# A change to a kernel

A Trainium2 kernel in raw Bass. Each change is traced through the code before it is run; then its result is given, and at the end why.

## The inputs

From the reference program:

~~~python
D_MODEL = 1024
BATCH = 1
SEQ = 256
DEPTH = 1
CHUNK = 64
POOL_GROUPS = 4
POOL_WINDOWS = (2, 4, 8, 16)
POOL_WIDTH = D_MODEL // 2
POOL_GROUP_DIM = POOL_WIDTH // POOL_GROUPS
SB_HEAD_DIM = 64
SB_HEADS = D_MODEL // 128
SB_WIDTH = SB_HEADS * SB_HEAD_DIM
SB_BLOCK = 128
MEM_LEN = 256
X_HEADS = 4
X_HEAD_DIM = D_MODEL // 16
X_WIDTH = X_HEADS * X_HEAD_DIM
N_BRANCHES = 3
D_FF = -(-8 * D_MODEL // (3 * 256)) * 256
RMS_EPS = 1e-6
IN_WIDTH = POOL_WIDTH + 3 * SB_WIDTH + X_WIDTH + N_BRANCHES * D_MODEL
HEAD_DIM = 64
MOBA_HEADS = 8
MOBA_BLOCK = 256
MOBA_TOPK = 3
DSA_HEADS = 8
DSA_MAX_TOPK = 256
IDX_HEADS = 8
IDX_DIM = 64
N_GROUPS = 4
EXPERTS_PER_GROUP = 8
N_EXPERTS = N_GROUPS * EXPERTS_PER_GROUP
EXPERT_TOPK = 2
EXPERT_FF = 512
DISPATCH_BLOCK = 256
Q_CHUNK = 128
ROPE_THETA = 10000.0
NEG = -1e30
MOBA_WIDTH = MOBA_HEADS * HEAD_DIM
DSA_WIDTH = DSA_HEADS * HEAD_DIM
IDX_SCALE = (IDX_HEADS * IDX_DIM) ** -0.5
IN_COLS = sum(IN_SIZES)
def setup_inputs(seed=0):
    out = dict(first_inputs(seed))
    for name, value in second_inputs(seed + 1).items():
        if name != "x":
            out[name + "_2"] = value
    return out
def setup_inputs(seed=0):
    import zlib
    import numpy as np
    out = dict(_drawn_inputs(seed))
    spreads = {}
    factors = {'pool_scale': 2.792,
     'norm_mem': 6.942,
     'norm_ffn_post': 3.063,
     'g_mix_2': 4.26,
     'g_ffn_2': 4.033,
     'b_group_2': 8.0,
     'b_expert_2': 16.01,
     'g_final_2': 8.093}
    for name, (base, spread) in spreads.items():
        noise = np.random.default_rng([zlib.crc32(name.encode()), seed]).standard_normal(out[name].shape)
        drawn = base * np.exp(spread * noise) if base else spread * noise
        out[name] = __import__('jax').numpy.asarray(drawn.astype(out[name].dtype))
    for name, factor in factors.items():
        out[name] = (out[name] * factor).astype(out[name].dtype)
    return out
~~~

## The kernel

This version passes the check below. Parts that the changes do not touch are left out, as marked.

~~~python
import numpy as np
import concourse.bass as bass
from concourse import mybir
F32 = mybir.dt.float32
F32R = mybir.dt.float32r
I32 = mybir.dt.int32
ACT = mybir.ActivationFunctionType
ALU = mybir.AluOpType
AX = mybir.AxisListType
P = 128
T = 256
TB = T // P
D = 1024
KC = D // P
DH = 64
# ... lines 16 to 18 left out
UNIT = 2048
UC = 256
EPS = 1e-6
NEG = -1e30
# ... lines 23 to 25 left out
GROUPS, PER_GROUP = 4, 8
EXPERTS = GROUPS * PER_GROUP
EFF = 512
SLOTS = 32
CHOICE_WARM = 15
QUAD = 4
WINDOWS = (2, 4, 8, 16)
# ... lines 33 to 40 stand in the diff
def make_table():
    t = np.zeros((P, TABLE_W), np.float32)
    def put(name, value):
        a, b = TABLE[name]
        t[:, a:b] = value
# ... lines 46 to 49 left out
    rot = np.zeros((P, P), np.float32)
    for p in range(P):
        if p % DH < DH // 2:
            rot[p + DH // 2, p] = -1.0
# ... lines 54 to 60 stand in the diff
    put("cos", np.tile(np.cos(ang), (1, 2)))
    put("sin", np.tile(np.sin(ang), (1, 2)))
    put("slot", np.arange(SLOTS)[None, :])
    put("rev", EXPERTS - np.arange(EXPERTS)[None, :])
# ... lines 65 to 67 left out
def make_windows():
    b = np.zeros((P, len(WINDOWS), CAUSAL), np.float32)
    for g, w in enumerate(WINDOWS):
        full = np.zeros((T, T), np.float32)
        for t in range(T):
            lo = max(t + 1 - w, 0)
# ... lines 74 to 78 left out
def unit_plan(a):
    units = []
    def add(name, w, c0, kc=KC, cols=UC, k0=0, **more):
        src = w[k0 * P:(k0 + kc) * P, c0:c0 + cols].rearrange("(c p) n -> p c n", p=P)
        units.append(dict(name=name, src=[(0, cols, src)], kc=kc, cols=cols, **more))
# ... lines 84 to 105 left out
    def add_down(i):
        src = down[i * UC:(i + 1) * UC, :].rearrange("(c p) n -> p c n", p=P)
        units.append(dict(name="down", src=[(0, D, src)], kc=2, cols=D, form="F", i=i))
# ... lines 109 to 115 left out
    src = w2.rearrange("(c p) n -> p c n", p=P)
    units.append(dict(name="kiwi", kc=KC, cols=136, form="K",
                      src=[(0, DH, src[:, :, 3584:3584 + DH]), (DH, 136, src[:, :, 3584:3656])]))
# ... lines 119 to 133 left out
ROPED = ("kiwi", "qi", "kb", "qb", "ka", "qa")
EXP_AND_LN = 6
BY_VECTOR = ("merge", "u", "out", "out2", "q", "k", "xq")
BY_HALF = ()
# ... lines 138 to 234 left out
def layers_kernel(nc, a, table, windows, out):
    units = unit_plan(a)
# ... lines 237 to 241 left out
    at = base
    def put(name, shape, dt):
        nonlocal at
        t = nc.alloc_sbuf_tensor_at(name, shape, dt, offset=at)
        at += -(-4 * int(np.prod(shape[1:])) // 32) * 32
        return t
# ... lines 248 to 259 left out
    o_hi = put("o_hi", [P, 10, T], F32R)
    o_lo = put("o_lo", [P, 10, T], F32R)
    o_end = at
    h_at = at
# ... lines 264 to 273 stand in the diff
    w_route = put("w_route", [P, KC, 36], F32)
    b_route = put("b_route", [P, 36], F32)
    softmax = put("softmax", [P, 16], F32)
    index_w = put("index_w", [P, TB, 8], F32)
    best8 = put("best8", [P, TB, 8], F32)
    passes_i = put("passes_i", [P, 1], I32)
# ... lines 280 to 286 stand in the diff
    where = temp_at
    def temp(name, shape, dt=F32, at_=None):
        nonlocal where
        if at_ is None:
            at_ = where
            where += 4 * int(np.prod(shape[1:]))
            assert where <= temp_end, name
# ... lines 294 to 299 stand in the diff
    k1 = temp("k1", [P, 4, T])
    v1 = temp("v1", [P, TB, 512])
# ... lines 302 to 319 left out
    where = heads_end
# ... lines 321 to 333 left out
    even_w3 = nc.alloc_sbuf_tensor_at("even_w3", [P, KC, EFF], F32, offset=x_at)
    sum_hi2 = nc.alloc_sbuf_tensor_at("sum_hi2", [P, KC, T], F32R, offset=arena_at + 6 * SLOT_B)
    sum_lo2 = nc.alloc_sbuf_tensor_at("sum_lo2", [P, KC, T], F32R, offset=arena_at + 7 * SLOT_B)
    extra_w1 = nc.alloc_sbuf_tensor_at("extra_w1", [P, KC, EFF], F32, offset=o_at)
# ... lines 338 to 344 stand in the diff
    def moe(name, shape, dt=F32, where=None):
        nonlocal mo
        size = -(-4 * int(np.prod(shape[1:])) // 32) * 32
        if where is None:
            where = mo
            mo += size
        assert mo <= split_end, name
        return nc.alloc_sbuf_tensor_at(name, shape, dt, offset=where)
# ... lines 353 to 362 left out
    chosen = moe("chosen", [P, TB, EXPERTS])
# ... lines 364 to 374 left out
    ps = nc.alloc_psum_tensor("ps", [P, 8, 512], F32)
    bank_of, banks_of, bank_before = {}, {}, {}
# ... lines 377 to 390 left out
        bank_of[u], banks_of[u], bank_before[u] = banks[0], banks, [last_in.get(bank) for bank in banks]
        for i, bank in enumerate(banks):
# ... lines 393 to 399 left out
    rope_of = {u: r for r, u in enumerate(u for u, x in enumerate(units) if x["name"] in ROPED)}
# ... lines 401 to 407 left out
    def sem(name):
        return nc.alloc_semaphore(name)
# ... lines 410 to 416 left out
    out_act, out_dve = sem("unit_out_act"), sem("unit_out_dve")
    in_mem, in_rows, in_ident, in_table, in_win, in_mix = (
        sem(f"in_{n}") for n in ("mem", "rows", "ident", "table", "windows", "mix"))
# ... lines 420 to 434 left out
    two_sum, pool_sum, dve_sum = sem("two_branch_sum"), sem("pool_merge_sum"), sem("dve_merge_sum")
    hg_ready, route_T, route_out = sem("hg_ready"), sem("route_T"), sem("route_out")
# ... lines 437 to 448 stand in the diff
    in_route, count_done = sem("in_route"), sem("count_done")
    logit_done, route_sel, rank_done, passes_ready = (sem(n) for n in ("logit_done", "route_sel", "rank_done",
# ... lines 451 to 467 left out
    fin_ready = [sem("final_ready0"), sem("final_ready1")]
    def landings(u):
# ... lines 470 to 481 stand in the diff
            eng.wait_ge(out_act, outs(u, False))
    def kind(k):
        return "sb" if k < 8 else "x" if k < 12 else "moba" if k < 20 else "dsa"
# ... lines 485 to 496 left out
    def piece_ended(eng, m):
        u = piece_list[m][0]
        if m + 1 < len(piece_list) and piece_list[m + 1][0] == u:
            eng.wait_ge(piece_done, m + 1 - sum(v < u for v in piece_at))
        else:
            eng.wait_ge(unit_done, u + 1)
# ... lines 503 to 522 left out
    def _(sp):
        def load(u):
# ... lines 525 to 528 left out
            for c0, c1, src in units[u]["src"]:
                sp.dma_start(dst[:, :, c0:c1], src).then_inc(landed[u % 3], 16)
        for tb in range(TB):
            sp.dma_start(h[:, tb, :], a["x"][0, P * tb:P * tb + P, :]).then_inc(in_x[tb], 16)
        for u in range(2):
            dst = ring[:, u, :].rearrange("p (c n) -> p c n", c=KC // 2)
            for half, landing in enumerate((half_in[u], landed[u])):
                part = slice(2 * half, 2 * half + 2)
                sp.dma_start(dst[:, part, :], units[u]["src"][0][2][:, part, :]).then_inc(landing, 16)
# ... lines 538 to 544 left out
        with sp.Fori(2, NF - 1) as i:
            addresses = [sp.snap(i * UC), sp.snap(i * UC + FF), sp.snap(i * 2 - 2)]
            freed = [sp.snap(i * 3 + (S2 - 3 + j - 2)) for j in range(3)]
            for j in range(3):
                s = (S2 + j) % 3
                sp.wait_ge(lo_ready, freed[j])
                if j < 2:
                    dst = ring[:, s, :].rearrange("p (c n) -> p c n", c=KC)
                    src = up_v[:, :, bass.ds(addresses[j], UC)]
                else:
                    dst = ring[:, s, :].rearrange("p (c n) -> p c n", c=2)
                    src = down_v[:, bass.ds(addresses[j], 2), :]
# ... lines 557 to 560 left out
        def expert_load(e, places, which, landing):
            src = sources[which][:, bass.ds(e, 1), :, :].rearrange("p e c n -> p (e c) n")
            sp.dma_start(places[which], src).then_inc(landing, 16)
        def half_load(which, half):
            n = (KC, KC, 4)[which] // 2
            part = slice(n * half, n * half + n)
# ... lines 567 to 609 left out
        for which in range(3):
# ... lines 611 to 616 left out
        for which in (1, 2):
            expert_load(6, third_w, which, in_third3[which])
        for which in range(3):
# ... lines 620 to 641 left out
    def _(pool):
# ... lines 643 to 650 left out
        def inverse_root_by_block(n):
            event = post_event[n]
            for tb in range(TB):
# ... lines 654 to 666 stand in the diff
            pool.wait_ge(piece_out, m + 1)
            nc.gpsimd.tensor_tensor(total, total, part, ALU.add).then_inc(ended, 1)
# ... lines 669 to 695 left out
    def _(pe):
        mm = nc.tensor.matmul
# ... lines 698 to 701 left out
        def unit(u):
            x = units[u]
            kc, cols, s = x["kc"], x["cols"], u % 3
            hi = w_hi[:, s, 0:kc * cols].rearrange("p (c n) -> p c n", c=kc)
            lo = w_lo[:, s, 0:kc * cols].rearrange("p (c n) -> p c n", c=kc)
# ... lines 707 to 713 left out
            for before in bank_before[u]:
                if before is not None:
                    wait_out(pe, *before)
# ... lines 717 to 720 left out
            dense(x, bank_of[u], hi, lo, part_ready).then_inc(unit_done, 1)
# ... lines 722 to 779 left out
        def dense(x, bank, hi, lo, part_ready=None):
# ... lines 781 to 825 left out
        def triple(i):
            for j in range(3):
# ... lines 828 to 830 left out
                hi = w_hi[:, s, :].rearrange("p (c n) -> p c n", **shape)
                lo = w_lo[:, s, :].rearrange("p (c n) -> p c n", **shape)
# ... lines 833 to 836 left out
                dense(x, 2 * j, hi, lo).then_inc(unit_done, 1)
        after_norm = (first["p"], first["mk"], first["g"], first["kiwi"])
        def row(n):
            pe.wait_ge(root_done, mean_turn[norm_event[n]])
            for tb in range(TB):
                scale = stat[:, norm_event[n], 6 + tb:7 + tb].to_broadcast([P, P])
                last = mm(ps[:, (6, 6, 7, 2)[n], P * tb:P * tb + P], scale, ident, start=True, stop=True)
# ... lines 844 to 850 stand in the diff
                                           src[:, tb, P * c:P * c + P], ident)
            return last
        def turn_over(src, g):
            turn_block(src, g, 0)
            turn_block(src, g, 1).then_inc(norm_T, 1)
        def norm(n):
            if n == 0:
                pe.wait_ge(ones_ready, 1)
                keep_warm(8, 0)
                pe.wait_ge(in_ident, 16)
                pe.wait_ge(in_pre, 16)
                nc.tensor.transpose(ps[:, 7, 0:8], rows[0:8, :], ident[0:8, 0:8]).then_inc(vec_T, 1)
# ... lines 863 to 872 left out
            else:
# ... lines 874 to 876 left out
                nc.tensor.transpose(ps[:, 7, 0:44], rows[:, :], ident[0:44, 0:44]).then_inc(vec_T, 1)
                for g in range(4):
                    turn_over(mem_tok, g)
        def scores(k, lo):
            q, kk, v, p0 = head_in(k)
            if k >= lo + 2:
                pe.wait_ge(mid_ready, k - 1)
            bank = 4 + k % 2
# ... lines 885 to 894 left out
            last.then_inc(z_done, 1)
        def middle(k, lo):
            pe.wait_ge(mid_ready, k + 1)
            if k >= lo + 2:
# ... lines 899 to 908 stand in the diff
                        last = nc.tensor.transpose(m[:, T * mb + P * tb:T * mb + P * tb + P],
                                                   src[:, T * tb + P * mb:T * tb + P * mb + P], ident)
# ... lines 911 to 913 left out
            last.then_inc(mid_done, 1)
        def values(pair, lo):
            k = pair[1]
            pe.wait_ge(right_ready, k + 1)
            if k >= lo + 4:
                pe.wait_ge(pair_out, k // 2 - 1)
# ... lines 920 to 923 left out
            for (_, _, v, _), o, r in both:
# ... lines 925 to 928 left out
                last.then_inc(o_done, 1)
# ... lines 930 to 941 left out
        for step, *arg in plan:
# ... lines 943 to 964 left out
            elif step == "unit":
                u = arg[0]
                if units[u]["name"] == "merge":
                    if units[u]["b"] == 0:
                        pe.wait_ge(*((pool_out, 1) if u < G0 else (pair_out, 10)))
                    else:
                        pe.wait_ge(pair_out, 6 if u < G0 else 14)
# ... lines 972 to 974 left out
            elif step == "pool_window":
# ... lines 976 to 978 left out
                for g in range(4):
                    dst = ps[:, 6, T * g:T * g + T] if g < 2 else ps[:, 7, T * (g - 2):T * (g - 2) + T]
                    col = slice(P * g, P * g + P)
                    mm(dst, p_tok[:, 0, col], win[:, g, 0:T], start=True, stop=False)
# ... lines 983 to 989 stand in the diff
                    dst = ps[:, 6, T * g:T * g + T] if g < 2 else ps[:, 7, T * (g - 2):T * (g - 2) + T]
                    last = mm(dst, pool_w_sb[:, g, :], mixed[:, g, :], start=True, stop=True)
                last.then_inc(pool_p, 1)
            elif step == "heads":
                s_, m_, v_ = arg
                lo = 0 if max(s_ + m_ + v_) < 12 else 12
# ... lines 996 to 1000 left out
                if 12 in s_:
                    pe.wait_ge(rope_done, N_ROPE)
# ... lines 1003 to 1016 left out
            elif step == "rope":
                r, u = arg
                wait_out(pe, u)
# ... lines 1020 to 1027 stand in the diff
                    p0 = DH * (i % 2)
                    q, kk, bank = qi[p0:p0 + DH, i // 2, :], ki[p0:p0 + DH, :], 4 + i % 2
# ... lines 1030 to 1032 left out
                    mm(ps[:, bank, P:CAUSAL], q[:, P:T], kk, start=True, stop=True).then_inc(ix_z, 1)
# ... lines 1034 to 1045 left out
        route_logits(3)
        keep_warm(CHOICE_WARM, 5)
# ... lines 1048 to 1056 stand in the diff
            if not looped:
                pe.wait_ge(n3_ready, 2)
            pe.wait_ge(hot_part, q * 2 + 2)
            for c in range(KC):
# ... lines 1061 to 1085 left out
            def add_to_tokens(e):
# ... lines 1087 to 1092 left out
                for tb in range(TB):
                    for g in range(4):
                        part = slice(SLOTS * g, SLOTS * g + SLOTS)
# ... lines 1096 to 1136 left out
    def _(act):
        chain = [0]
        fn = nc.scalar.activation
        def link(ins):
            chain[0] += 1
            ins.then_inc(act_chain, 1)
            act.wait_ge(act_chain, chain[0])
# ... lines 1144 to 1150 stand in the diff
            r += n
        act.dma_start(pool_w_sb[:, :, :], a["w_pool_mix"][0].rearrange("g c d -> c g d")).then_inc(in_mix, 16)
# ... lines 1153 to 1157 left out
        def split_one(u):
# ... lines 1159 to 1163 left out
            fn(w_hi[:, u % 3, 0:n], ring[:, u % 3, 0:n], ACT.Copy).then_inc(hi_ready, 1)
        def split_ffn(i, j):
# ... lines 1166 to 1171 left out
            fn(w_hi[:, s, :], ring[:, s, :], ACT.Copy).then_inc(hi_ready, 1)
        tokens = {"p": p_tok, "v": v1, "vb": vb, "va": va}
        def evacuate(u):
            x = units[u]
            name, j = x["name"], x.get("j", 0)
            full = ps[:, bank_of[u], :]
# ... lines 1178 to 1190 left out
            if name == "mk":
                fn(mk[:, 2 * j:2 * j + 2, :].rearrange("p a b -> p (a b)"), full, ACT.Copy).then_inc(out_act, 1)
            elif name == "mv":
                fn(mv[:, :, UC * j:UC * j + UC], full.rearrange("p (a b) -> p a b", a=2), ACT.Copy)\
                    .then_inc(out_act, 1)
# ... lines 1196 to 1207 stand in the diff
            for tb in range(TB):
                ready(tb)
                ins = fn(junk[:, :], src[:, tb, :], ACT.Square, accum_out=stat[:, event, tb:tb + 1])
# ... lines 1211 to 1216 left out
        def split_half(u, half):
            part = slice(UNIT // 2 * half, UNIT // 2 * half + UNIT // 2)
            act.wait_ge((half_in[u], landed[u])[half], 16)
            fn(w_hi[:, u, part], ring[:, u, part], ACT.Copy).then_inc((hi_half, hi_ready)[half], 1)
        def memory_hi(g):
            act.wait_ge(f_ready, g + 1)
            fn(o_hi[:, 2 * g:2 * g + 2, :].rearrange("p a b -> p (a b)"),
               x_f[:, 2 * g:2 * g + 2, :].rearrange("p a b -> p (a b)"), ACT.Copy).then_inc(xh_ready, 1)
        def squares_of_block(n, tb):
            act.wait_ge(h_tok[tb], 4 * (n - 2) + 4)
            ins = fn(junk[:, :], h[:, tb, :], ACT.Square, accum_out=stat[:, norm_event[n], tb:tb + 1])
            link(ins) if tb == 0 else ins.then_inc(sq_done, 1)
# ... lines 1229 to 1242 stand in the diff
                for tb in range(TB):
                    ins = fn(prob_b[s][:, c[tb]:c[tb + 1]], src[:, c[tb]:c[tb + 1]], ACT.Exp,
                             bias=softmax[:, 8 * s + tb:8 * s + tb + 1], scale=scale,
                             accum_out=softmax[:, 8 * s + 2 + tb:8 * s + 3 + tb])
                    link(ins) if tb == 0 else ins.then_inc(exp_done, 1)
        def middle(k):
            if k >= 12:
                act.wait_ge(mid_done, k + 1)
# ... lines 1251 to 1257 stand in the diff
                act.wait_ge(vec_ready, 1)
                for g in range(2):
# ... lines 1260 to 1296 left out
            elif step == "unit":
# ... lines 1298 to 1309 left out
                elif units[u]["name"] == "out2":
                    half = units[u]["p"]
                    for tb in range(TB if units[u]["j"] else 0):
                        part = h[:, tb, 512 * half:512 * half + 512]
# ... lines 1314 to 1324 left out
            elif step == "sigmoid":
                wait_out(act, (first["merge"], second_merge)[arg[0]] - 1)
                g = (gates, gates2)[arg[0]]
                for b, j in arg[1]:
                    part = g[:, 8 * b + 2 * j:8 * b + 2 * j + 2, :].rearrange("p a b -> p (a b)")
                    fn(part, part, ACT.Sigmoid).then_inc(sig_ready, 1)
            elif step == "finish":
                j = arg[0]
                act.wait_ge(sum_T, (0 if used <= G0 else 4) + j + 1)
                fn(chunks_of(x_hi if used <= G0 else sum_hi2, j), in_chunks(2 + j), ACT.Copy).then_inc(sum_hi, 1)
            elif step == "row":
                pass
            elif step == "pool_window":
                act.wait_ge(pool_w, 1)
                for b in range(2):
                    ins = fn(mixed[:, 2 * b:2 * b + 2, :].rearrange("p a b -> p (a b)"), ps[:, 6 + b, :], ACT.Copy)
                    link(ins) if b == 0 else ins.then_inc(pool_mixed, 1)
            elif step == "heads":
                for k in arg[1]:
# ... lines 1344 to 1349 stand in the diff
                    if i >= 2:
                        act.wait_ge(ix_acc, i - 1)
                    fn(score_b[i % 2][:, 0:CAUSAL], ps[:, 4 + i % 2, 0:CAUSAL], ACT.Relu).then_inc(ix_relu, 1)
            elif step == "ffn":
# ... lines 1354 to 1357 left out
                def gate(i, done):
                    take_low(low_g, 0, done, gate_low)
                    act.wait_ge(gate_out, i + 1)
                    fn(silu_g[:, :], silu_g[:, :], ACT.Silu).then_inc(out_act, 1)
# ... lines 1362 to 1384 left out
        def quad_body(q):
            e0 = act.snap(q * QUAD) if not isinstance(q, int) else 0
            act.wait_ge(xg_half, q + 1)
            fn(xg[:, 0:4, :].rearrange("p a b -> p (a b)"), ps[:, 4, :], ACT.Copy).then_inc(xg_part, 1)
            for e in range(QUAD):
                act.wait_ge(e_up, e0 + (e + 1))
                fn(silu_e[:, :], ps[:, 6, 0:P], ACT.Silu).then_inc(e_silu, 1)
                if e == 0:
                    act.wait_ge(gt_done, q + 1)
                    fn(gate_T[:, 0:2, :].rearrange("p a b -> p (a b)"), ps[:, 4, :], ACT.Copy).then_inc(gt_ready, 1)
                act.wait_ge(e_y, e0 + (e + 1))
                fn(y_part[:, e % 2, :], ps[:, 7, 0:UC], ACT.Copy).then_inc(e_yA, 1)
# ... lines 1397 to 1401 left out
        act.wait_ge(comb_done, n_pass * EXPERTS)
# ... lines 1403 to 1411 left out
        fn(n3[:, 0, :], n3[:, 0, :], ACT.Copy, scale=stat[:, last_event, 6:7]).then_inc(fin_ready[0], 1)
    @block.vector
    def _(dve):
        chain = [0]
        v = nc.vector
        def link(ins):
            chain[0] += 1
            ins.then_inc(dve_chain, 1)
            dve.wait_ge(dve_chain, chain[0])
# ... lines 1421 to 1438 left out
        def flat(x):
            return x.rearrange("p a b -> p (a b)")
# ... lines 1441 to 1464 left out
        def split_half(u, half):
            part = slice(UNIT // 2 * half, UNIT // 2 * half + UNIT // 2)
# ... lines 1467 to 1476 left out
        def memory_lo(g):
            dve.wait_ge(xh_ready, 4 + g + 1)
            part = slice(2 * g, 2 * g + 2)
            v.tensor_tensor(flat(o_lo[:, part, :]), flat(x_f[:, part, :]), flat(o_hi[:, part, :]).bitcast(F32),
                            ALU.subtract).then_inc(x_ready, 1)
# ... lines 1482 to 1489 left out
        def add_block(n, tb, *gs):
            dve.wait_ge(post_root, TB * n + tb + 1)
            for g in gs:
                cols = slice(UC * g, UC * g + UC)
                v.scalar_tensor_tensor(h[:, tb, cols], y_tok[:, tb, cols], stat[:, post_event[n], 6 + tb:7 + tb],
                                       h[:, tb, cols], ALU.mult, ALU.add).then_inc(h_tok[tb], 1)
        def low(n, g):
# ... lines 1497 to 1537 left out
        def maxima(k):
            kd, z, s = kind(k), ps[:, 4 + k % 2, :], k % 2
            dve.wait_ge(z_done, k + 1)
            if kd != "sb":
# ... lines 1542 to 1544 left out
                else:
                    hide = const("hide") if kd == "moba" else score[:, :]
                    for tb, (c0, c1) in enumerate(columns):
                        link(v.tensor_tensor_reduce(out=score_b[s][:, c0:c1], in0=z[:, c0:c1],
                                                    in1=hide[:, c0:c1], scale=1.0, scalar=-3e38, op0=ALU.add,
                                                    op1=ALU.max,
# ... lines 1551 to 1556 stand in the diff
            if kind(k) == "sb":
                v.tensor_tensor(expo_b[k % 2][:, 0:CAUSAL], expo_b[k % 2][:, 0:CAUSAL], m[:, 0:CAUSAL],
                                ALU.subtract).then_inc(expo_ready, 1)
            else:
                n = 2 * T if kind(k) == "x" else CAUSAL
                v.tensor_copy(right_b[k % 2][:, 0:n], m[:, 0:n]).then_inc(right_ready, 1)
        def take_pair(k):
            if k % 2:
                o, c = ps[:, (7, 3)[k // 2 % 2], 0:T], pair_slot(k)
                dve.wait_ge(o_done, k + 1)
                link(v.tensor_copy(o_hi[:, c, :], o))
                v.tensor_tensor(o_lo[:, c, :], o, o_hi[:, c, :].bitcast(F32), ALU.subtract).then_inc(pair_out, 1)
        def weights(k):
# ... lines 1570 to 1579 stand in the diff
                for tb in range(TB):
# ... lines 1581 to 1591 stand in the diff
            dve.wait_ge(sig_ready, (4 * (0, 2, 1)[b] if u < G0 else 12 + 4 * b) + j + 1)
            part, total = (flat(g[:, n + 2 * j:n + 2 * j + 2, :]) for n in (8 * b, 0))
            piece_ended(dve, m)
            v.tensor_tensor(part, part, ps[:, m % 2, :], ALU.mult).then_inc(piece_out, 1)
            if b == 1 and j >= 2:
# ... lines 1597 to 1599 left out
                v.tensor_tensor(total, total, part, ALU.add).then_inc(dve_sum, 1)
        def finish(j, layer):
            count = 4 * layer + j + 1
            dve.wait_ge(sum_hi, count)
            to_hi, to_lo = (sum_hi2, sum_lo2) if layer else (x_hi, x_lo)
# ... lines 1605 to 1616 stand in the diff
        def ffn():
            def gate(i, done):
# ... lines 1619 to 1622 left out
                v.tensor_tensor(halves(silu_g[:, :]), ps[:, 0:2, 0:T], halves(low_g[:, :]), ALU.add).then_inc(gate_read, 1)
                dve.wait_ge(gate_read, i + 1)
                v.tensor_tensor(halves(silu_g[:, :]), halves(silu_g[:, :]), row_twice, ALU.mult).then_inc(gate_out, 1)
            def up(i, done):
                dve.wait_ge(unit_done, done)
                dve.wait_ge(up_low, i + 1)
                v.tensor_tensor(halves(act_f[:, :]), ps[:, 2:4, 0:T], halves(low_u[:, :]), ALU.add).then_inc(up_read, 1)
# ... lines 1630 to 1632 left out
                dve.wait_ge(out_act, i + (outs(G0 - 1, False) + 1))
                v.tensor_tensor(act_f[:, :], act_f[:, :], silu_g[:, :], ALU.mult).then_inc(up_out, 1)
                dve.wait_ge(up_out, i + 1)
            def parts(i):
                o = 2 if isinstance(i, int) and i == NF - 1 else 0
                hi, lo = flat(o_hi[:, o:o + 2, :]), flat(o_lo[:, o:o + 2, :])
                v.tensor_copy(hi, act_f[:, :]).then_inc(act_hi, 1)
                dve.wait_ge(act_hi, i + 1)
                v.tensor_tensor(lo, act_f[:, :], hi.bitcast(F32), ALU.subtract).then_inc(act_ready, 1)
# ... lines 1642 to 1661 left out
        def take_turned(r):
            at_r = route_gain + 4 * (r // 2)
            dve.wait_ge(route_T, r + 1)
            if r >= 2:
# ... lines 1666 to 1672 stand in the diff
            if step == "norm" and arg[0] == 0:
                dve.wait_ge(vec_T, 1)
# ... lines 1675 to 1713 left out
            elif step == "unit":
# ... lines 1715 to 1741 left out
                elif units[u]["name"] == "out2" and units[u]["j"]:
# ... lines 1743 to 1746 left out
                    for tb in range(TB):
                        dve.wait_ge(*((unit_done, u + 1) if tb else (tok_half, wide_pair[u] + 1)))
                        part = h[:, tb, cols]
                        v.tensor_tensor(part, part, ps[:, banks_of[u][tb], :], ALU.add).then_inc(tok_out, 1)
                        wait_out(dve, u, tb)
                        v.tensor_tensor(n3g[:, tb, :, 64 * half:64 * half + 64].rearrange("t c p -> t p c"),
                                        part.rearrange("t (p c) -> t p c", c=KC),
                                        gain_rows[0][:, cols].rearrange("t (p c) -> t p c", c=KC), ALU.mult)\
                            .then_inc(hg_ready, 1)
                        if half:
                            take_turned(2 + tb)
# ... lines 1758 to 1765 stand in the diff
                    gain = vec[:, 16 + g:17 + g]
                    link(v.tensor_scalar(o_hi[:, g, :], src, gain, None, ALU.mult))
                    ins = v.scalar_tensor_tensor(o_lo[:, g, :], src, gain, o_hi[:, g, :].bitcast(F32), ALU.mult,
                                                 ALU.subtract)
                    link(ins) if g < 3 else ins.then_inc(pool_out, 1)
            elif step == "heads":
                if max(sum(arg, [])) < 12:
# ... lines 1773 to 1780 stand in the diff
                    for part, ks in ((take_pair, arg[2]), (maxima, arg[0]), (weights, arg[0])):
                        for k in ks:
                            part(k)
# ... lines 1784 to 1788 left out
            elif step == "index":
                for i in (arg[0], arg[0] + 1):
                    dve.wait_ge(ix_relu, i + 1)
                    for tb, (c0, c1) in enumerate(columns):
                        w, src = index_w[:, tb, i:i + 1], score_b[i % 2][:, c0:c1]
# ... lines 1794 to 1800 left out
                    link(v.tensor_tensor(work[:, :], score[:, :], const("hide"), ALU.add))
# ... lines 1802 to 1807 left out
                link(v.tensor_tensor(score[:, :], score[:, :], const("hide"), ALU.add))
# ... lines 1809 to 1811 left out
        link(v.tensor_scalar(slot_no[:, :], const("slot"), 1.0, None, ALU.add))
# ... lines 1813 to 1846 left out
        dve.wait_ge(rank_done, 1)
# ... lines 1848 to 1864 left out
            link(v.tensor_scalar(exp_in[:, 0, 0:8], const("steps"), r_s[:, 8, 0:1], None, ALU.is_lt))
# ... lines 1866 to 1954 left out
~~~

## The check

Each version is built for the chip and then run in the instruction-level simulator with its race detector on. The run must end, and the outputs must be finite and agree with the reference within bounds. A version can fail by a data race, a semaphore race, a deadlock, NaN or inf, wrong values, a read of memory that it has not written, or a refusal by the build. The simulator fills memory that was never written with NaN and refuses most reads of bytes that still belong to an earlier tile. The race detector takes semaphore waits and drains, with what follows from them, as order. Queue order serves between TensorE's matmuls and transposes, except in the row-tile case below; on another engine it does not order a compute instruction's write after an earlier compute instruction's read, whatever the distance. It also counts as data races, when nothing orders them, two engines on one PSUM bank and 32-partition quadrant, reads included; two matmuls from different row tiles of one tiling mode into one bank and quadrant; and two Pool instructions in which different Q7 cores both read or both write the same 16 partitions, the cores being counted from each operand's start partition. A wait on an engine's compute instruction covers its earlier compute instructions. Most reads of SBUF or PSUM bytes last written under another tensor's name are refused, padding included.

## Change 1, to the kernel above

~~~diff
--- before.py
+++ after.py
@@ -33,8 +33,8 @@
 CAUSAL = P + T
 TABLE = {}
 _at = 0
-for _name, _n in (("ident", P), ("before", P), ("later", P), ("rotate", P), ("keep", CAUSAL), ("hide", CAUSAL),
-                  ("cos", 2 * T), ("sin", 2 * T), ("slot", SLOTS), ("rev", EXPERTS), ("revg", GROUPS), ("steps", 8)):
+for _name, _n in (("later", P), ("rotate", P), ("past", CAUSAL), ("hide", CAUSAL), ("cos", 2 * T), ("sin", 2 * T),
+                  ("before", P), ("slot", SLOTS), ("rev", EXPERTS), ("revg", GROUPS), ("steps", 8), ("ident", P)):
     TABLE[_name] = (_at, _at + _n)
     _at += _n
 TABLE_W = _at
@@ -54,7 +54,7 @@
         else:
             rot[p - DH // 2, p] = 1.0
     put("rotate", rot)
-    put("keep", np.concatenate([i < j, np.ones((P, P)), i < j], 1))
+    put("past", np.where(np.concatenate([i < j, np.ones((P, P), bool), i < j], 1), 0.0, NEG))
     put("hide", np.where(np.concatenate([j <= i, np.ones((P, P), bool), j <= i], 1), 0.0, NEG))
     inv = np.power(np.float32(10000.0), -np.arange(0, DH, 2, dtype=np.float32) / np.float32(DH))
     ang = (np.arange(T, dtype=np.float32)[None, :] * inv[np.arange(P) % (DH // 2)][:, None]).astype(np.float32)
@@ -264,10 +264,13 @@
     h = put("h", [P, TB, D], F32)
     gain_rows = [put(f"gain_row{i}", [P, D], F32) for i in range(2)]
     assert at - h_at == 16384
-    tab_at = at
-    tab = put("tab", [P, TABLE_W], F32)
+    fixed_at = at
+    fixed = put("fixed", [P, 2, P], F32R)
+    later_r, rotate_r = fixed[:, 0, :], fixed[:, 1, :]
+    tab = put("tab", [P, TABLE_W - 2 * P], F32)
     vec = put("vec", [P, 44], F32)
-    ones = put("ones", [P, P], F32)
+    ones_r = put("ones", [P, P], F32R)
+    ones = ones_r[:, :].bitcast(F32)
     stat = put("stat", [P, 8, 8], F32)
     sq_part = put("sq_part", [P, TB, 4], F32)
     minus_half = put("minus_half", [P, TB], F32)
@@ -280,7 +283,7 @@
     assert at <= nc.sbuf_usable_end, (at, nc.sbuf_usable_end)
     def const(name):
         lo, hi = TABLE[name]
-        return tab[:, lo:hi]
+        return tab[:, lo - 2 * P:hi - 2 * P]
     ident = const("ident")
     temp_at = arena_at + 4 * SLOT_B
     temp_end = arena_at + 12 * SLOT_B
@@ -294,6 +297,10 @@
         return nc.alloc_sbuf_tensor_at(name, shape, dt, offset=at_)
     hw = [[temp(f"head_{n}{i}", [P, 2 * T]) for i in range(2)] for n in ("score", "prob", "expo", "right")]
     score_b, prob_b, expo_b, right_b = hw
+    soft_h, soft_l = ([nc.alloc_sbuf_tensor_at(f"soft_{n}{i}", [P, CAUSAL], F32R, offset=temp_at + 2048 * (at0 + i))
+                       for i in range(2)] for n, at0 in (("high", 2), ("low", 0)))
+    rope_h, rope_l = ([nc.alloc_sbuf_tensor_at(f"rope_{n}{i}", [P, 2 * T], F32R, offset=temp_at + 2048 * (at0 + i))
+                       for i in range(2)] for n, at0 in (("high", 2), ("low", 6)))
     heads_end = where
     p_tok = temp("p_tok", [P, TB, 512])
     q1 = temp("q1", [P, 4, T])
@@ -338,7 +345,7 @@
     extra_w3 = nc.alloc_sbuf_tensor_at("extra_w3", [P, KC, EFF], F32, offset=h_at)
     n3 = nc.alloc_sbuf_tensor_at("n3", [P, TB, D], F32, offset=o_at)
     assert TABLE["sin"][1] - TABLE["later"][0] == TB * D
-    n3g = nc.alloc_sbuf_tensor_at("n3g", [P, TB, KC, P], F32, offset=tab_at + 4 * TABLE["later"][0])
+    n3g = nc.alloc_sbuf_tensor_at("n3g", [P, TB, KC, P], F32, offset=fixed_at)
     n3T = nc.alloc_sbuf_tensor_at("n3T", [P, 2, 4, P], F32, offset=o_at + 16384)
     assert U % 3 == 0
     mo = split_place(U - 1)
@@ -437,12 +444,14 @@
     vec_T = sem("vec_T")
     sq_done, mean_done, root_done, norm_T = (sem(n) for n in ("sq_done", "mean_done", "rstd_done", "norm_T"))
     pool_w, pool_mixed, pool_p, pool_out = (sem(n) for n in ("pool_w", "pool_mixed", "pool_p", "pool_out"))
-    z_done, prep_done, exp_done, mid_ready, mid_done, expo_ready, a_done, right_ready, o_done, pair_out = (
-        sem(n) for n in ("z_done", "prep_done", "exp_done", "mid_ready", "mid_done", "expo_ready", "a_done",
+    z_done, prep_done, exp_done, mid_ready, mid_done, expo_ready, soft_full, soft_high, right_ready, o_done, pair_out = (
+        sem(n) for n in ("z_done", "prep_done", "exp_done", "mid_ready", "mid_done", "expo_ready", "soft_full", "soft_high",
                          "right_ready", "o_done", "pair_out"))
     merged_ready = sem("merged_ready")
     act_hi, act_ready = sem("ffn_act_hi"), sem("ffn_act_ready")
     rot_done, rope_done, wi_T = sem("rot_done"), sem("rope_done"), sem("wi_out")
+    fixed_ready = sem("fixed_ready")
+    rope_hi, rope_full, rope_cos, rope_lo = (sem(n) for n in ("rope_hi", "rope_full", "rope_cos", "rope_lo"))
     ix_z, ix_relu, ix_acc = sem("index_z"), sem("index_relu"), sem("index_acc")
     act_chain, dve_chain = sem("act_chain"), sem("dve_chain")
     ones_ready = sem("ones_ready")
@@ -470,12 +479,14 @@
         return 16 * sum(len(units[v]["src"]) for v in range(u % 3, u + 1, 3))
     def outs(u, vector):
         return sum((x["name"] in BY_VECTOR) == vector for x in units[:u + 1]
-                   if x["form"] not in ("F", "W") and x["name"] not in BY_HALF + ("merge",))
+                   if x["form"] not in ("F", "W") and x["name"] not in BY_HALF + ("merge",) + ROPED)
     def wait_out(eng, u, half=1):
         if units[u]["name"] == "merge":
             eng.wait_ge(piece_out, piece_at[u] + len(units[u]["js"]) - 1 + half)
         elif units[u]["form"] == "W":
             eng.wait_ge(tok_out, 2 * wide_pair[u] + half + 1)
+        elif units[u]["name"] in ROPED:
+            eng.wait_ge(*((rope_lo, rope_of[u] + 1) if rope_of[u] < 2 else (rope_cos, rope_of[u] - 1)))
         elif units[u]["name"] in BY_VECTOR:
             eng.wait_ge(out_dve, outs(u, True))
         else:
@@ -654,13 +665,14 @@
                 pool.wait_ge(post_mean, TB * n + tb + 1)
                 nc.gpsimd.tensor_tensor(stat[:, event, 6 + tb:7 + tb], stat[:, event, 2 + tb:3 + tb],
                                         minus_half[:, tb:tb + 1], ALU.pow).then_inc(post_root, 1)
-        rest = TABLE["ident"][1]
+        rest = TABLE["ident"][0]
         inverse_root(0)
         pool.wait_ge(landed[4 % 3], landings(4))
         pool.dma_start(win[:, :, :], windows).then_inc(in_win, 16)
         inverse_root(1)
         pool.wait_ge(landed[6 % 3], landings(6))
-        pool.dma_start(tab[:, rest:], table[:, rest:]).then_inc(in_table, 16)
+        pool.dma_start(prob_b[0][:, 0:2 * P], table[:, 0:2 * P]).then_inc(in_table, 16)
+        pool.dma_start(tab[:, 0:rest - 2 * P], table[:, 2 * P:rest]).then_inc(in_table, 16)
         def add_branch(g, b, j, ended, m):
             total = g[:, 2 * j:2 * j + 2, :].rearrange("p a b -> p (a b)")
             part = g[:, 8 * b + 2 * j:8 * b + 2 * j + 2, :].rearrange("p a b -> p (a b)")
@@ -844,7 +856,7 @@
             last.then_inc(row_done, 1)
         def keep_warm(n, bank):
             for _ in range(n):
-                mm(ps[:, bank, 0:P], ones[:, :], ones[:, :], start=True, stop=True)
+                mm(ps[:, bank, 0:P], ones, ones, start=True, stop=True)
         def turn_block(src, g, tb):
             for c in (2 * g, 2 * g + 1):
                 last = nc.tensor.transpose(ps[:, 2 + g, T * (c % 2) + P * tb:T * (c % 2) + P * tb + P],
@@ -899,10 +911,15 @@
                 pe.wait_ge(right_ready, k - 1)
             m, src = ps[:, (6, 2)[k % 2], :], prob_b[k % 2]
             if kind(k) == "sb":
-                later = const("later")
-                mm(m[:, 0:T], later, src[:, 0:T], start=True, stop=False)
-                mm(m[:, P:T], ones[:, :], src[:, T:CAUSAL], start=False, stop=True)
-                last = mm(m[:, T:CAUSAL], later, src[:, T:CAUSAL], start=True, stop=True)
+                high, low = soft_h[k % 2], soft_l[k % 2]
+                if k == 0:
+                    pe.wait_ge(fixed_ready, 1)
+                mm(m[:, 0:T], later_r, high[:, 0:T], start=True, stop=False)
+                mm(m[:, 0:T], later_r, low[:, 0:T], start=False, stop=False)
+                mm(m[:, P:T], ones_r[:, :], high[:, T:CAUSAL], start=False, stop=False)
+                mm(m[:, P:T], ones_r[:, :], low[:, T:CAUSAL], start=False, stop=True)
+                mm(m[:, T:CAUSAL], later_r, high[:, T:CAUSAL], start=True, stop=False)
+                last = mm(m[:, T:CAUSAL], later_r, low[:, T:CAUSAL], start=False, stop=True)
             elif kind(k) == "x":
                 for tb in range(TB):
                     for mb in range(TB):
@@ -983,7 +1000,7 @@
                     last = mm(dst[:, P:T], p_tok[:, 1, col], win[:, g, T:CAUSAL], start=False, stop=True)
                 last.then_inc(pool_w, 1)
             elif step == "pool_mix":
-                pe.wait_ge(in_table, 16)
+                pe.wait_ge(in_table, 32)
                 pe.wait_ge(pool_mixed, 1)
                 pe.wait_ge(in_mix, 16)
                 for g in range(4):
@@ -1020,8 +1037,8 @@
                 if r >= 1:
                     pe.wait_ge(rope_done, r)
                 n = T if r == 0 else 2 * T
-                mm(ps[:, 7, 0:n], const("rotate"), prob_b[r % 2][:, 0:n], start=True, stop=True)\
-                    .then_inc(rot_done, 1)
+                mm(ps[:, 7, 0:n], rotate_r, rope_h[r % 2][:, 0:n], start=True, stop=False)
+                mm(ps[:, 7, 0:n], rotate_r, rope_l[r % 2][:, 0:n], start=False, stop=True).then_inc(rot_done, 1)
             elif step == "index":
                 pe.wait_ge(rope_done, 3)
                 for i in (arg[0], arg[0] + 1):
@@ -1048,9 +1065,9 @@
         pe.wait_ge(route_sel, 1)
         mm(ps[:, 4, 0:2 * EXPERTS], const("before"), chosen[:, :, :].rearrange("p b e -> p (b e)"), start=True,
            stop=False)
-        mm(ps[:, 4, EXPERTS:2 * EXPERTS], ones[:, :], chosen[:, 0, :], start=False, stop=True).then_inc(rank_done, 1)
-        mm(ps[:, 7, 0:EXPERTS], ones[:, :], chosen[:, 0, :], start=True, stop=False)
-        mm(ps[:, 7, 0:EXPERTS], ones[:, :], chosen[:, 1, :], start=False, stop=True).then_inc(count_done, 1)
+        mm(ps[:, 4, EXPERTS:2 * EXPERTS], ones, chosen[:, 0, :], start=False, stop=True).then_inc(rank_done, 1)
+        mm(ps[:, 7, 0:EXPERTS], ones, chosen[:, 0, :], start=True, stop=False)
+        mm(ps[:, 7, 0:EXPERTS], ones, chosen[:, 1, :], start=False, stop=True).then_inc(count_done, 1)
         def quad_body(q):
             looped = not isinstance(q, int)
             e0 = pe.snap(q * QUAD) if looped else q * QUAD
@@ -1144,7 +1161,7 @@
         nc.scalar.add_instruction(mybir.InstLoadActFuncSet(act_func_set_id=EXP_AND_LN, ins=[], outs=[],
                                                            name=nc.get_next_instruction_name()))
         act.dma_start(rows[0:8, :], a["norm_mix_pre"][0].rearrange("(r n) -> r n", n=P)).then_inc(in_pre, 16)
-        act.dma_start(ident, table[:, 0:P]).then_inc(in_ident, 16)
+        act.dma_start(ident, table[:, TABLE["ident"][0]:TABLE_W]).then_inc(in_ident, 16)
         r = 8
         for name, n in (("norm_mem", 8), ("pool_scale", 4), ("norm_ffn_pre", 8), ("g_mix_2", 8), ("g_ffn_2", 8)):
             act.dma_start(rows[r:r + n, :], a[name][0].rearrange("(r n) -> r n", n=P)).then_inc(in_rows, 16)
@@ -1196,12 +1213,12 @@
             elif name == "kiwi":
                 act.wait_ge(sq_done, 4)
                 link(fn(score_b[0][0:8, 0:T], full[0:8, T:2 * T], ACT.Copy, scale=512.0 ** -0.5))
-                fn(prob_b[0][:, 0:T], full[:, 0:T], ACT.Copy).then_inc(out_act, 1)
+                fn(rope_h[0][:, 0:T], full[:, 0:T], ACT.Copy).then_inc(rope_hi, 1)
             elif name in ROPED:
                 r = rope_of[u]
                 if r >= 2:
-                    act.wait_ge(rope_done, r - 1)
-                fn(prob_b[r % 2][:, :], full, ACT.Copy).then_inc(out_act, 1)
+                    act.wait_ge(rot_done, r - 1)
+                fn(rope_h[r % 2][:, :], full, ACT.Copy).then_inc(rope_hi, 1)
             else:
                 raise ValueError(name)
         def squares(event, src, ready, junk=junk):
@@ -1229,14 +1246,14 @@
         def scores(k):
             s = k % 2
             if kind(k) == "sb":
-                act.wait_ge(z_done, k + 1)
+                act.wait_ge(prep_done, k + 1)
                 if k >= 2:
-                    act.wait_ge(mid_ready, k - 1)
-                link(fn(score_b[s][:, 0:CAUSAL], ps[:, 4 + s, 0:CAUSAL], ACT.Abs))
+                    act.wait_ge(mid_done, k - 1)
+                link(fn(score_b[s][:, 0:CAUSAL], expo_b[s][:, 0:CAUSAL], ACT.Abs))
                 link(fn(score_b[s][:, 0:CAUSAL], score_b[s][:, 0:CAUSAL], ACT.Exp, scale=-1.0))
                 fn(score_b[s][:, 0:CAUSAL], score_b[s][:, 0:CAUSAL], ACT.Ln, bias=1.0).then_inc(exp_done, 1)
             else:
-                act.wait_ge(prep_done, k - 7)
+                act.wait_ge(prep_done, k + 1)
                 scale = 1.0 if kind(k) == "x" else 0.125
                 c = (0, T, 2 * T) if kind(k) == "x" else (0, P, CAUSAL)
                 src = ps[:, 4 + s, :] if kind(k) == "x" else score_b[s]
@@ -1251,7 +1268,11 @@
                 fn(right_b[k % 2][:, 0:CAUSAL], ps[:, (6, 2)[k % 2], 0:CAUSAL], ACT.Copy).then_inc(right_ready, 1)
             if kind(k) == "sb":
                 act.wait_ge(expo_ready, k + 1)
-                fn(right_b[k % 2][:, 0:CAUSAL], expo_b[k % 2][:, 0:CAUSAL], ACT.Exp).then_inc(a_done, 1)
+                fn(right_b[k % 2][:, 0:CAUSAL], expo_b[k % 2][:, 0:CAUSAL], ACT.Exp).then_inc(right_ready, 1)
+        def soft_high_part(k):
+            if kind(k) == "sb":
+                act.wait_ge(soft_full, k + 1)
+                fn(soft_h[k % 2][:, :], score_b[k % 2][:, 0:CAUSAL], ACT.Copy).then_inc(soft_high, 1)
         used = 0
         for step, *arg in plan:
             if step == "norm" and arg[0] == 0:
@@ -1344,6 +1365,8 @@
                     middle(k)
                 for k in arg[0]:
                     scores(k)
+                for k in arg[0]:
+                    soft_high_part(k)
             elif step == "index":
                 for i in (arg[0], arg[0] + 1):
                     act.wait_ge(ix_z, i + 1)
@@ -1551,6 +1574,13 @@
                                                     accum_out=softmax[:, 8 * s + 4 + tb:8 * s + 5 + tb]))
                 v.tensor_scalar(softmax[:, 8 * s:8 * s + 2], softmax[:, 8 * s + 4:8 * s + 6],
                                 -1.0 if kd == "x" else -0.125, None, ALU.mult).then_inc(prep_done, 1)
+        def hide_later(k):
+            if kind(k) == "sb":
+                dve.wait_ge(z_done, k + 1)
+                if k >= 2:
+                    dve.wait_ge(right_ready, k - 1)
+                v.tensor_tensor(expo_b[k % 2][:, 0:CAUSAL], ps[:, 4 + k % 2, 0:CAUSAL], const("past"), ALU.add)\
+                    .then_inc(prep_done, 1)
         def take_middle(k):
             m = ps[:, (6, 2)[k % 2], :]
             dve.wait_ge(mid_done, k + 1)
@@ -1570,10 +1600,10 @@
             kd, z, s = kind(k), ps[:, 4 + k % 2, :], k % 2
             dve.wait_ge(exp_done, k + 1)
             if kd == "sb":
-                soft = prob_b[s][:, 0:CAUSAL]
-                link(v.scalar_tensor_tensor(soft, z[:, 0:CAUSAL], 0.0, score_b[s][:, 0:CAUSAL], ALU.max, ALU.add))
-                link(v.tensor_tensor(expo_b[s][:, 0:CAUSAL], z[:, 0:CAUSAL], soft, ALU.subtract))
-                v.tensor_tensor(soft, soft, const("keep"), ALU.mult).then_inc(mid_ready, 1)
+                soft, seen = score_b[s][:, 0:CAUSAL], expo_b[s][:, 0:CAUSAL]
+                v.scalar_tensor_tensor(soft, seen, 0.0, soft, ALU.max, ALU.add).then_inc(soft_full, 1)
+                dve.wait_ge(soft_full, k + 1)
+                link(v.tensor_tensor(seen, seen, soft, ALU.subtract))
             else:
                 cut = (0, T, 2 * T) if kd == "x" else (0, P, CAUSAL)
                 link(v.reciprocal(softmax[:, 8 * s + 6:8 * s + 8], softmax[:, 8 * s + 2:8 * s + 4]))
@@ -1581,11 +1611,12 @@
                     part = prob_b[s][:, cut[tb]:cut[tb + 1]]
                     ins = v.tensor_scalar(part, part, softmax[:, 8 * s + 6 + tb:8 * s + 7 + tb], None, ALU.mult)
                     link(ins) if tb == 0 else ins.then_inc(mid_ready, 1)
-        def keep_past(k):
+        def soft_low_part(k):
             if kind(k) == "sb":
-                dve.wait_ge(a_done, k + 1)
-                right = right_b[k % 2][:, 0:CAUSAL]
-                v.tensor_tensor(right, right, const("keep"), ALU.mult).then_inc(right_ready, 1)
+                s = k % 2
+                dve.wait_ge(soft_high, k + 1)
+                v.tensor_tensor(soft_l[s][:, :], score_b[s][:, 0:CAUSAL], soft_h[s][:, :].bitcast(F32), ALU.subtract)\
+                    .then_inc(mid_ready, 1)
         def piece(m):
             u, b, j = piece_list[m]
             g = gates if u < G0 else gates2
@@ -1605,12 +1636,29 @@
             v.tensor_tensor(chunks_of(to_lo, j), in_chunks(2 + j), chunks_of(to_hi, j).bitcast(F32), ALU.subtract)\
                 .then_inc(merged_ready, 1)
         roped = {"qi": qi, "kb": kb, "qb": qb, "ka": ka, "qa": qa}
+        def take_roped(u):
+            r, src = rope_of[u], ps[:, bank_of[u], :]
+            s, n = r % 2, T if r == 0 else 2 * T
+            dve.wait_ge(rope_hi, r + 1)
+            if r >= 2:
+                dve.wait_ge(rope_done, r - 1)
+            v.tensor_tensor(rope_l[s][:, 0:n], src[:, 0:n], rope_h[s][:, 0:n].bitcast(F32), ALU.subtract)\
+                .then_inc(rope_lo, 1)
+            if r < 2:
+                dve.wait_ge(rope_lo, r + 1)
+                v.tensor_tensor(expo_b[s][:, 0:n], rope_h[s][:, 0:n].bitcast(F32), rope_l[s][:, 0:n].bitcast(F32),
+                                ALU.add).then_inc(rope_full, 1)
+            else:
+                v.tensor_tensor(expo_b[s][:, 0:n], src[:, 0:n], const("cos")[:, 0:n], ALU.mult).then_inc(rope_cos, 1)
         def rope(r, u):
-            wait_out(dve, u)
             s, n = r % 2, T if r == 0 else 2 * T
             name = units[u]["name"]
             dst = ki[:, :] if r == 0 else flat(roped[name][:, 2 * units[u]["j"]:2 * units[u]["j"] + 2, :])
-            link(v.tensor_tensor(expo_b[s][:, 0:n], prob_b[s][:, 0:n], const("cos")[:, 0:n], ALU.mult))
+            if r < 2:
+                dve.wait_ge(rope_full, r + 1)
+                link(v.tensor_tensor(expo_b[s][:, 0:n], expo_b[s][:, 0:n], const("cos")[:, 0:n], ALU.mult))
+            else:
+                dve.wait_ge(rope_cos, r - 1)
             dve.wait_ge(rot_done, r + 1)
             link(v.tensor_tensor(right_b[s][:, 0:n], ps[:, 7, 0:n], const("sin")[:, 0:n], ALU.mult))
             v.tensor_tensor(dst, expo_b[s][:, 0:n], right_b[s][:, 0:n], ALU.add).then_inc(rope_done, 1)
@@ -1666,7 +1714,7 @@
                 dve.wait_ge(logit_part, r - 1)
             v.tensor_tensor(n3T[:, r % 2, :, :], in_chunks(4 + r % 2),
                             vec[:, at_r:at_r + 4].unsqueeze(2).to_broadcast([P, 4, P]), ALU.mult).then_inc(route_out, 1)
-        v.memset(ones[:, :], 1.0).then_inc(ones_ready, 1)
+        v.memset(ones, 1.0).then_inc(ones_ready, 1)
         dve.wait_ge(ones_ready, 1)
         used = 0
         for step, *arg in plan:
@@ -1758,8 +1806,12 @@
                 elif u == out20 + 2:
                     take_turned(0)
                     take_turned(1)
+                elif u in rope_of:
+                    take_roped(u)
             elif step == "pool_mix":
-                dve.wait_ge(in_table, 16)
+                dve.wait_ge(in_table, 32)
+                v.tensor_copy(flat(fixed[:, :, :]), prob_b[0][:, 0:2 * P]).then_inc(fixed_ready, 1)
+                dve.wait_ge(fixed_ready, 1)
                 dve.wait_ge(pool_p, 1)
                 for g in range(4):
                     src = ps[:, 6 + g // 2, T * (g % 2):T * (g % 2) + T]
@@ -1773,8 +1825,8 @@
                     for k in arg[0]:
                         if kind(k) != "sb":
                             maxima(k)
-                    for part, ks in ((take_middle, arg[1]), (take_pair, arg[2]), (keep_past, arg[1]),
-                                     (weights, arg[0])):
+                    for part, ks in ((take_middle, arg[1]), (take_pair, arg[2]), (hide_later, arg[0]),
+                                     (weights, arg[0]), (soft_low_part, arg[0])):
                         for k in ks:
                             part(k)
                 else:
~~~

### Trace

1. Inventory, in diff order.
 - The table is reordered, and `keep` becomes the additive mask `past`.
 - `fixed` (F32R, two 128-column matrices) is split from `tab`; `ones` becomes a bitcast view of `ones_r`.
 - `const` is shifted by 2*P. The aliases `soft_h/soft_l` and `rope_h/rope_l` lie over the head buffers, and `n3g` moves to `fixed_at`.
 - New semaphores: `soft_full`, `soft_high`, `fixed_ready`, `rope_hi/full/cos/lo`. `a_done` goes.
 - `outs` and `wait_out` treat ROPED apart.
 - The Pool queue stages the table in two DMAs, so `in_table` reaches 32.
 - PE uses hi/lo products for the sb middle and for rope.
 - ACT reads masked scores from `expo_b` and writes `soft_h` and `rope_h`.
 - DVE gains `hide_later`, `soft_low_part`, `take_roped` and the `fixed` copy, and loses `keep_past`.

2. Table arithmetic. later 0:128, rotate 128:256, past 256:640, hide 640:1024, cos 1024:1536, sin 1536:2048, before 2048:2176, then 32+32+4+8 to 2252, ident 2252:2380. `sin` end minus `later` start is 2048 = TB*D, so the assert holds. `tab` has 2124 columns, 8496 bytes, padded to 8512; with `fixed` at 1024 that is 9536. The old table took 9520, padded to 9536. Growth is zero. `n3g` covers 8192 bytes: `fixed` plus `tab` columns 0:1792, which ends exactly before `before`.

3. Table loads. `tab[:, 0:rest - 2 * P]` has 1996 columns and so does `table[:, 2 * P:rest]`. The ident DMA has 128 on both sides. Both Pool DMAs increment `in_table` by 16, and the printed waiters take the full total of 32, so no partial completion can satisfy them.

4. Staging. Is `prob_b[0]` free between the DMA and `tensor_copy(flat(fixed...), prob_b[0][:, 0:2 * P])`? The kiwi unit would write the same bytes as `rope_h[0]`, but its source is `w2`, the second layer, and `pool_mix` is in the first. The next printed overlapping writer is `soft_h[0]` for k=0. It waits `soft_full` 1, from DVE after its wait on `fixed_ready`. Whether an early temporary such as `mem_tok` or `junk` lies there is decided by left-out lines.

5. Operand kinds. `later_r`, `rotate_r`, `ones_r` and all new moving operands are F32R. `fixed` is written through an F32R copy; its entries 0 and ±1 are exact. `ones_r` is filled by `v.memset(ones, 1.0)` through an F32 view of the same tensor, so the name agrees and 1.0 needs no rounding. The Trainium skill does not say that a builder demands an F32R writer; this stays a residual risk. `hide_later` reads one PSUM and one SBUF input, below the limit of one PSUM tensor input in the Trainium skill's PSUM page.

6. Values for sb. Masked entries become about -1e30: Abs gives 1e30, Exp with scale -1 gives 0, Ln(1+0) gives 0, and max(seen,0)+0 gives 0. Then `seen - soft` stays near -1e30 and the last Exp gives 0. Unmasked entries match the old formula, and both `keep` products are replaced.

7. PSUM accumulation. The product on m[:,0:256] starts with high and adds low; `ones_r` adds high and low to 128:256. Then 256:384 starts afresh and adds its low. The second start clears the bank's bits only after the first columns are complete, and data is not cleared.

8. Head buffers for k=0,1. PE z; DVE `hide_later` writes `expo_b` (`prep_done` 1,2); ACT Abs/Exp/Ln gives `exp_done`; DVE forms soft in `score_b` (`soft_full`); ACT writes `soft_h` (`soft_high`); DVE writes `soft_l` over `score_b` (`mid_ready`). ACT runs both `scores` before either `soft_high_part`, and DVE both `weights` before `soft_low_part`, so no cycle forms. The overlay write waits `soft_high`, and `seen - soft` is linked, so the old bytes have no outstanding reader.

9. k=2. ACT waits `mid_done` 1, so PE has read `soft_h[0]` and `soft_l[0]` before `score_b[0]` is rewritten. `hide_later(2)` waits `right_ready` 1, which covers ACT's last read of `expo_b[0]`. PE z into bank 4 waits `mid_ready` 1, after the only z reader. The same holds to k=7.

10. Mixed producers of `right_ready`. ACT now makes the first 8 increments and DVE `take_middle(8)` the ninth. Can the ninth stand in for ACT's eighth? With the printed pair pipeline, DVE `weights(8)` waits `exp_done` 9, and ACT queues `middle` of 6 and 7 before `scores(8)`. A wait on ACT's later instruction covers its earlier ones, and PE middle(8) needs `mid_ready` 9. The ninth is therefore ordered after the eighth. `prep_done` reaches k+1 because `hide_later` supplies eight increments and `maxima` continues, one per head, all on DVE. A pair mixing 7 and 8 would break this, but banks and `pair[1]` go by even-odd pairs.

11. prob buffer at k=8. ACT's x exponential overwrites the bytes of `soft_h[0]`. ACT's earlier `middle(6)` waited `expo_ready`, which follows `mid_done` 7, so PE has finished.

12. Rope counts. r=0 and r=1 wait `rope_lo` 1 and 2; r=2 waits `rope_cos` 1. `rope_cos` follows `rope_lo` on DVE, so it covers both the PSUM reads and `rope_l`. `outs` drops exactly the units whose `out_act` increments vanished.

13. Rope reuse. `take_roped(r)` waits `rope_done` r-1 before `rope_l` or `expo_b` of that parity is rewritten. `right_b` is overwritten in `rope` only after `rot_done` r+1. DVE waits here for its own earlier `rope(r-2)`; a plan with unit r before rope r-2 would hang. The plan's rope placement is left out.

14. `rope_h` reuse. ACT at r=2 waits `rot_done` 1, which implies `rope_lo` 1 but not `rope_full` 1, and `rope_full` also reads `rope_h[0]`. Is that read ordered? ACT also evacuates only after PE has done the r=2 unit, and PE needs that unit's low weights from DVE. If that split follows `take_roped` of r=0, or a PE wait on `rope_done` 1 comes before that unit, the read is covered. The lines placing the splits and ropes are left out, so this is a possible race, not a shown one. For r=3, `rot_done` 2 implies `rope_done` 1, which covers it.

15. Weighing. No printed line shows a certain fault. The riskiest new access is ACT's write of `rope_h[0]` at r=2 against DVE's `rope_full` read, closed only by the unit's low-weight dependency. Next come the staging bytes and the F32 memset of `ones`. The softplus chain is closed by `act.wait_ge(mid_done, k - 1)` and `dve.wait_ge(soft_high, k + 1)`. The forecast is a pass; if it fails, a data race is likeliest.

Verdict before the run: it passes the check (chance of passing: 66 in 100).

### Result

The version failed with a data race.

~~~text
RaceCondition: Single-core race (core 0)
WRITE(rope_high0_82) without proper synchronization with prior op READ(rope_high0_82) which is DVE instruction #335, but this WRITE is only synchronized with DVE instructions through #334.
Prior Instruction I-6469 : DVE TensorTensor wait:S[rope_lo]>=1 out=[dt.float32@head_expo0_74_set:[[512, 128], [1, 256]]] in=[dt.float32@rope_high0_82_set:[[512, 128], [1, 256]], dt.float32@rope_low0_84_set:[[512, 128], [1, 256]]] op=AluOpType.add  update:S[rope_full]++1
Current Instruction I-5504 : ACT Activation wait:S[rot_done]>=1 out=[dt.float32r@rope_high0_82_set:[[512, 128], [1, 512]]] in=[dt.float32@ps_set+512:[[4096, 128], [1, 512]], 0, 1, 0] func=ActivationFunctionType.Copy  update:S[rope_hi]++1
~~~

## Trying a fix

Step 14 found this: ACT I-5504 waits `rot_done` 1, while DVE I-6469 (#335, `rope_full` 1) is unordered past #334. Its r=3 clearance is not shown: `rope_done` 1 covers `rope_full` 2 only if DVE issues that add before `rope` of r=0. ACT's overwrite can wait for the matching `rope_full`; only r=0 and r=1 have one.

~~~diff
--- before.py
+++ after.py
@@ -1219,4 +1219,6 @@
                 if r >= 2:
                     act.wait_ge(rot_done, r - 1)
+                    if r < 4:
+                        act.wait_ge(rope_full, r - 1)
                 fn(rope_h[r % 2][:, :], full, ACT.Copy).then_inc(rope_hi, 1)
             else:
~~~

The ACT copies for r=2 and r=3 now follow the DVE sums that read `rope_h[0]` and `rope_h[1]`. From r=4 on, the last DVE reader is the low part, which `rot_done` already covers. `rope_full` reaches 2 in `take_roped(1)`, which needs only the two earlier `rope_hi` increments, so no cycle should form. No bytes or counts change. The remaining risk is a second fault in the rope or expert stages that this race hid; a pass is the likelier outcome. Chance of passing: 80 in 100.

The patched version passed the check.

The run confirms that the two waits remove the race and leave no deadlock; the patched version was not run on a chip. The patch cures the fault and keeps the rest of the change. The r=3 wait was not tested alone. The forecast's "needs only the two earlier `rope_hi` increments" is too narrow: `dve.wait_ge(rope_lo, r + 1)` and DVE's earlier queue come first too.

## Why change 1 failed

The deciding rule is the checker's: semaphore waits and drains, with what follows from them, count as order. Before the change, `act.wait_ge(rope_done, r - 1)` came after all DVE reads of the slot. The new wait on `rot_done` 1 leads back to `rope_lo` 1, which DVE raises before the add that still reads `rope_h[0]`. The Trainium skill's overview says that engines run in parallel and that unsynchronised access to the same memory is a real hazard, so a chip has the same gap. Whether timing would ever let the write overtake the read is not run.

The trace in hindsight. Step 14 found the exact pair, then let an imagined route through the r=2 unit's low weights, or a PE wait on `rope_done` 1, keep the forecast at a pass. The low weights give order only if DVE makes them after the add, which no printed line says. The message shows that no such route reached #335.

The same step's claim for r=3 is not shown either. `rot_done` 2 implies `rope_lo` 2 and `rope_done` 1, but the last reader of `rope_h[1]` in `take_roped` raises `rope_full` 2. `rope_done` 1 belongs to r=0 and covers that add only if DVE issues it before `rope` of r=0, which the left-out plan decides. The patched version waits for `rope_full` 2 there; the failing version's r=3 case is not run.

Step 15 called the low-weight dependency what closes the access, though no line of it had been quoted. The possible hang of step 13 did not appear in the patched version, which keeps those waits. Step 5 puts `hide_later` below the limit of one PSUM tensor input; with one such input it is at the limit, which is allowed.

To carry over. When a change replaces a buffer-reuse wait by an earlier semaphore, list every reader of the old contents, including one issued just after the increment that the new wait leads back to, and find for each an order through waits or drains, direct or by way of other engines. A route that rests on lines not seen is not yet such an order.
